# A change to a kernel

A Trainium2 kernel in Tile for eight cores. Each change is traced through the code before it is run; then its result is given, and at the end why.

## The inputs

From the reference program:

~~~python
D_MODEL = 1024
BATCH = 1
SEQ = 512
DEPTH = 1
EPS = 1e-6
POOL_WINDOWS = (2, 4, 8, 16)
POOL_GROUPS = 4
POOL_WIDTH = D_MODEL // 2
POOL_GROUP_DIM = POOL_WIDTH // POOL_GROUPS
DN_HEADS = 8
DN_HEAD_DIM = 128
DN_WIDTH = DN_HEADS * DN_HEAD_DIM
CONV_WIDTH = 4
CHUNK = 64
PEER_HEADS = 8
N_KEYS = 128
N_EXPERTS = N_KEYS * N_KEYS
PEER_TOPK = 16
PEER_HALF = 128
PEER_QUERY_DIM = 2 * PEER_HALF
PEER_BLOCK = 64
SPLIT_POINTS = (
    POOL_WIDTH,
    POOL_WIDTH + 3 * DN_WIDTH,
    POOL_WIDTH + 4 * DN_WIDTH,
    POOL_WIDTH + 4 * DN_WIDTH + DN_HEADS,
    POOL_WIDTH + 4 * DN_WIDTH + 2 * DN_HEADS,
    POOL_WIDTH + 4 * DN_WIDTH + 2 * DN_HEADS + D_MODEL,
)
IN_COLS = POOL_WIDTH + 4 * DN_WIDTH + 2 * DN_HEADS + 2 * D_MODEL
kernel_name = "hybrid_pool_deltanet_peer_block"
_drawn_inputs = setup_float32
def setup_float32(seed: int = 0) -> dict:
    key = jax.random.key(0)
    ks = jax.random.split(key, 20)
    f32 = jnp.float32
    def nrm(k, shape, scale):
        return scale * jax.random.normal(k, shape, f32)
    def gain(k, shape):
        return 1.0 + 0.05 * jax.random.normal(k, shape, f32)
    dt = jnp.exp(jax.random.uniform(ks[7], (DEPTH, DN_HEADS), f32, math.log(1e-3), math.log(1e-1)))
    dt_bias = dt + jnp.log(-jnp.expm1(-dt))
    a_log = jnp.log(jax.random.uniform(ks[8], (DEPTH, DN_HEADS), f32, 1.0, 16.0))
    return {
        "x": jax.random.normal(ks[0], (BATCH, SEQ, D_MODEL), f32),
        "mix_norm_w": gain(ks[1], (DEPTH, D_MODEL)),
        "w_in": nrm(ks[2], (DEPTH, D_MODEL, IN_COLS), D_MODEL ** -0.5),
        "pool_w": nrm(ks[3], (DEPTH, POOL_GROUPS, POOL_GROUP_DIM, POOL_GROUP_DIM), POOL_GROUP_DIM ** -0.5),
        "pool_scale": 1.0 + 0.1 * jax.random.normal(ks[4], (DEPTH, POOL_WIDTH), f32),
        "conv_w": nrm(ks[5], (DEPTH, CONV_WIDTH, 3 * DN_WIDTH), CONV_WIDTH ** -0.5),
        "a_log": a_log,
        "dt_bias": dt_bias,
        "dn_norm_w": gain(ks[6], (DEPTH, DN_HEAD_DIM)),
        "w_pool_up": nrm(ks[9], (DEPTH, POOL_WIDTH, D_MODEL), POOL_WIDTH ** -0.5),
        "w_dn_up": nrm(ks[10], (DEPTH, DN_WIDTH, D_MODEL), DN_WIDTH ** -0.5),
        "w_mix_out": nrm(ks[11], (DEPTH, D_MODEL, D_MODEL), D_MODEL ** -0.5),
        "ffn_norm_w": gain(ks[12], (DEPTH, D_MODEL)),
        "peer_w_query": nrm(ks[13], (DEPTH, D_MODEL, PEER_HEADS * PEER_QUERY_DIM), D_MODEL ** -0.5),
        "peer_keys_1": nrm(ks[14], (DEPTH, PEER_HEADS, N_KEYS, PEER_HALF), PEER_HALF ** -0.5),
        "peer_keys_2": nrm(ks[15], (DEPTH, PEER_HEADS, N_KEYS, PEER_HALF), PEER_HALF ** -0.5),
        "peer_down": nrm(ks[16], (DEPTH, N_EXPERTS, D_MODEL), D_MODEL ** -0.5),
        "peer_up": nrm(ks[17], (DEPTH, N_EXPERTS, D_MODEL), PEER_HEADS ** -0.5),
        "final_norm_w": gain(ks[18], (D_MODEL,)),
    }
def setup_float32(seed=0):
    import zlib
    import numpy as np
    out = dict(_drawn_inputs(seed))
    spreads = {}
    factors = {}
    for name, (base, spread) in spreads.items():
        noise = np.random.default_rng([zlib.crc32(name.encode()), seed]).standard_normal(out[name].shape)
        drawn = base * np.exp(spread * noise) if base else spread * noise
        out[name] = __import__('jax').numpy.asarray(drawn.astype(out[name].dtype))
    for name, factor in factors.items():
        out[name] = (out[name] * factor).astype(out[name].dtype)
    return out
def setup_inputs():
    return {k: jnp.asarray(v).astype(jnp.bfloat16) for k, v in setup_float32(0).items()}
~~~

## The kernel

This version passes the check below. Parts that the changes do not touch are left out, as marked.

~~~python
from collections import deque
import ml_dtypes
import numpy as np
import concourse.bass as bass
import concourse.tile as tile
from concourse import mybir
from concourse.kernels.custom_comms.mesh import tile_mesh_einops_device
F32 = mybir.dt.float32
BF = mybir.dt.bfloat16
U32 = mybir.dt.uint32
ALU = mybir.AluOpType
ACT = mybir.ActivationFunctionType
AX = mybir.AxisListType
ET = mybir.EngineType
NC = 8
GROUPS = [list(range(NC))]
T = 512
D = 1024
TO = T // NC
EPS = 1e-6
NEG = -3.0e38
RECTS = ((0, 1, 16), (1, 1, 8), (2, 2, 5), (4, 4, 3), (8, 8, 1))
NCAND = sum(n * m for _, n, m in RECTS)
LEVELS = (2, 4, 8, 16, 32, 64, 128)
def input_shard_spec():
    return {}
def const_tables():
    i = np.arange(128)
    def bd(b):
        return (i[:, None] // b == i[None, :] // b).astype(np.float32)
# ... lines 31 to 46 left out
def kernel(tc: tile.TileContext, ins: dict, outs: list) -> None:
    with tc.manual_schedule(engines={ET.PE, ET.Activation, ET.DVE}):
        body(tc, ins, outs)
def body(tc, ins, outs):
# ... lines 51 to 53 left out
    V, S, G, PE = nc.vector, nc.scalar, nc.gpsimd, nc.tensor
# ... lines 55 to 62 left out
    with tc.tile_pool(name="cst", bufs=1) as cst, \
         tc.tile_pool(name="ps", bufs=5, space=bass.MemoryType.PSUM) as psp, \
         tc.tile_pool(name="ps2", bufs=3, space=bass.MemoryType.PSUM) as psq:
        def pst(shape=(128, 512), dt=F32):
            return psp.tile(list(shape), dt, name="ps", tag="ps")
        s2 = tc.tile_pool(name="s2", bufs=1, side="right")
        s2p = s2.__enter__()
        e1_cm = tc.tile_pool(name="e1", bufs=1, side="right")
        e1 = e1_cm.__enter__()
        sw = tc.tile_pool(name="sw", bufs=1, side="right")
        swp = sw.__enter__()
        ep_cm = tc.tile_pool(name="ep", bufs=1)
        ep = ep_cm.__enter__()
        ident = cst.tile([128, 128], BF, name="ident")
        ones_b = cst.tile([128, 512], BF, name="ones_b")
        ones_m = ones_b[:, 0:128]
        V.memset(ones_b[:], 1.0)
        rows = e1.tile([8, 128], BF, name="rows")
        rowc = e1.tile([12, 128], BF, name="rowc")
        rows2 = e1.tile([21, 128], BF, name="rows2")
        x_sb = e1.tile([128, 4, D], BF, name="x_sb", tag="x_sb")
        wh = {key: e1.tile([128, 8, n], BF, name="wh", tag=f"wh{key}")
              for key, n in (("K", 128), ("V", 128), ("Q", 128), ("Z", 128), ("0", 128), ("1", 128), ("P", 66))}
        adt = ep.tile([128, 2], BF, name="adt")
# ... lines 87 to 90 left out
        with tc.manual_schedule(engines={ET.Pool}):
# ... lines 92 to 96 left out
            Pz = ep.tile([128, 7, 4, 64], F32, name="Pz")
        S.preload_act_table_set("natural_log_exp_and_others")
        HB = 512
        def ldw(key, c, o=0, n=128):
            nc.sync.dma_start(out=wh[key][:, :, o:o + n], in_=w_in[:, :, bass.ds(c, n)])
# ... lines 102 to 105 left out
        cf = ep.tile([128, 2, 128], F32, name="cf")
# ... lines 107 to 111 left out
        mk = ep.tile([128, 7, 128], BF, name="mk")
# ... lines 113 to 117 left out
        ptab = ep.tile([128, 3, 128], BF, name="ptab")
# ... lines 119 to 123 left out
        downT = cst.tile([128, 8, 16, 128], BF, name="downT")
        hT = cst.tile([128, 8, TO], F32, name="hT")
        x2h = [cst.tile([128, 8, 4, TO], BF, name=f"x2{h}") for h in range(2)]
        xn2h = [cst.tile([128, 4, TO], BF, name=f"xn2{h}") for h in range(2)]
        def x2k(k):
            return x2h[k // 4][:, :, k % 4, :]
        eps_t = cst.tile([128, 1], F32, name="eps_t")
        epq = cst.tile([128, 1], F32, name="epq")
        e16 = cst.tile([128, 1], F32, name="e16")
        wq = cst.tile([128, 8, 256], BF, name="wq")
        keysT = cst.tile([128, 2, 128], BF, name="keysT")
        sel = cst.tile([128, TO], BF, name="sel")
# ... lines 136 to 138 left out
        TT = [ep.tile([128, 384], BF, name=f"TT{n}") for n in range(4)]
        Tm = [t_[:, 0:128] for t_ in TT]
        Tt = [t_[:, 128:256] for t_ in TT]
        dnup = swp.tile([128, 8, D], BF, name="dnup")
        plup = swp.tile([128, 4, D], BF, name="plup")
        plw = swp.tile([64, 8, 128], BF, name="plw")
        mixw = swp.tile([128, 8, D], BF, name="mixw")
        xo = s2p.tile([TO, D], BF, name="xo")
        kst = s2p.tile([128, 2, 128], BF, name="kst")
        dn_d = ins["peer_down"][0].rearrange("(a b) d -> a b d", b=128)
        dsts = {}
        def load_dn(q4, ap):
            nc.sync.dma_start(out=ap, in_=dn_d[:, bass.ds(pid * 16 + q4, 1), :].rearrange("a b d -> a (b d)"))
            dsts[q4] = ap
        def load_early():
            nc.sync.dma_start(out=dnup[:], in_=ins["w_dn_up"][0].rearrange("(k p) n -> p k n", p=128))
            nc.sync.dma_start(out=mixw[:], in_=ins["w_mix_out"][0].rearrange("(k p) n -> p k n", p=128))
            xa = e1.tile([128, 4, D], BF, name="xa", tag="x_sb")
            for q4 in range(4):
                load_dn(q4, xa[:, q4, :])
        def load_wq():
            V.memset(wq[0:1, 0, 0:2], 0.0)
            nc.sync.dma_start(out=wq[:], in_=ins["peer_w_query"][0].rearrange("(k p) n -> p k n", p=128)[:, :, bass.ds(pid * 256, 256)])
        def load_wh(keys):
            for key in keys:
                t_ = e1.tile([128, 8, 128], BF, name="xw", tag=f"wh{key}")
                V.memset(t_[0:1, 0, 0:2], 0.0)
                load_dn(4 + "KQVZ01".index(key), t_[:].rearrange("p k c -> p (k c)"))
# ... lines 167 to 174 left out
        def bg(n, engs="VA", pool="q", lag=1):
            for u in range(n):
                if nxt_unit[0] >= 32:
                    break
                q4, hh = divmod(nxt_unit[0], 2)
                dst = dsts[q4]
                if pool[u % len(pool)] == "q":
                    p = psq.tile([128, 4, 128], BF, name="psd", tag="psd")
                else:
                    p = pst([128, 4, 128], BF)
                for k in range(4):
                    kk = 4 * hh + k
                    PE.transpose(p[:, k, :], dst[:, kk * 128:(kk + 1) * 128], ident[:])
                def evac(e, p=p, q4=q4, hh=hh):
                    (V.tensor_copy if e == "V" else S.copy)(downT[:, 4 * hh:4 * hh + 4, q4, :], p[:])
                pend.append((evac, engs[nxt_unit[0] % len(engs)]))
                nxt_unit[0] += 1
                while len(pend) > lag:
                    f, e = pend.popleft()
                    f(e)
        def bg_flush():
            while pend:
                f, e = pend.popleft()
                f(e)
        def warm(n, pool="q"):
            for _ in range(n):
                p = pst() if pool == "p" else psq.tile([128, 512], F32, name="psd", tag="psd")
                PE.matmul(p[:], ones_m, ones_b[:], start=True, stop=True)
        vecs = e1.tile([128, 8], F32, name="vecs")
        vecc = e1.tile([128, 12], F32, name="vecc")
        vec2 = cst.tile([128, 21], F32, name="vec2")
        ss1 = e1.tile([128, 4], F32, name="ss1")
        rs1 = e1.tile([128, 4], F32, name="rs1")
        mh = ep.tile([128, 4], F32, name="mh")
        V.memset(mh[:], -0.5)
        xT = ep.tile([128, 8, T], BF, name="xT")
        pre = ep.tile([128, 3, T + 4], BF, name="pre")
        V.memset(pre[:, :, 0:4], 0.0)
        bin1 = ep.tile([128, 8, 3, TO], BF, name="bin1")
        bout1 = s2p.tile([128, 8, 3, TO], BF, name="bout1")
        V.memset(bin1[64:128, :, 2, :], 0.0)
        def ssq(i, a):
            junk = ep.tile([128, D], BF, name="junk", tag="scr", bufs=2)
            if a:
                act(junk[:], x_sb[:, i, :], ACT.Square, accum_out=ss1[:, i:i + 1])
            else:
                V.scalar_tensor_tensor(junk[:], x_sb[:, i, :], 1.0, x_sb[:, i, :], ALU.mult, ALU.mult,
                                       accum_out=ss1[:, i:i + 1])
        xb = {}
        def xtr(i):
            half, i2 = divmod(i, 2)
            for kk in range(2):
                if i2 == 0:
                    xb[half, kk] = pst([128, 4, 256], BF)
                for k in range(4):
                    PE.transpose(xb[half, kk][:, k, i2 * 128:(i2 + 1) * 128],
                                 x_sb[:, i, (4 * kk + k) * 128:(4 * kk + k + 1) * 128], ident[:])
        def xevac(half, engs="VAVAVAVA", o=0):
            for e, kx in zip(engs, (0, 4, 1, 5, 2, 6, 3, 7)[o:]):
                dst = xT[:, kx, half * 256:(half + 1) * 256]
                src = xb[half, kx // 4][:, kx % 4, :]
                if e == "V":
                    V.tensor_scalar(dst, src, vecs[:, kx:kx + 1], None, ALU.mult)
                else:
                    act(dst, src, ACT.Copy, scale=vecs[:, kx:kx + 1])
        def rows_t(src, n, dst):
            p = psq.tile([128, n], BF, name="psd", tag="psd")
            PE.transpose(p[:], src[:], ident[:n, :n])
            V.tensor_copy(dst[:], p[:])
        def rs_of(i, n=1):
            act(rs1[:, i:i + n], ss1[:, i:i + n], ACT.Ln, scale=1.0 / D, bias=eps_t[:])
            act(rs1[:, i:i + n], rs1[:, i:i + n], ACT.Exp, scale=-0.5)
        def scale_x(i, eng):
            eng.tensor_scalar(x_sb[:, i, :], x_sb[:, i, :], rs1[:, i:i + 1], 0.0, ALU.mult, ALU.add)
# ... lines 249 to 271 left out
        diag = ep.tile([128, 12, 128], BF, name="diag")
        def build_diag(j, eng):
            eng.tensor_tensor(diag[:, 4 * j:4 * j + 4, :], ident[:].unsqueeze(1).to_broadcast([128, 4, 128]),
                              vecc[:, 4 * j:4 * j + 4].unsqueeze(2).to_broadcast([128, 4, 128]), ALU.mult)
# ... lines 276 to 278 left out
        def pba_mm(n):
            for k in range(8):
                PE.matmul(pba[:, n, :], xT[:, k, n * 128:(n + 1) * 128], wh["P"][:, k, :], start=k == 0, stop=k == 7)
        def proj_half(key, wkey, h, pool=None):
            if h == 0:
                bag[key] = pst([128, T]) if pool else psq.tile([128, T], F32, name="psd", tag="psd")
            ts = slice(256 * h, 256 * h + 256)
            for k in range(8):
                PE.matmul(bag[key][:, ts], wh[wkey][:, k, :], xT[:, k, ts], start=k == 0, stop=k == 7)
        def proj_items(key, wkey, pool=None):
            def one(k):
                if k == 0:
                    bag[key] = pst([128, T]) if pool else psq.tile([128, T], F32, name="psd", tag="psd")
                PE.matmul(bag[key][:], wh[wkey][:, k, :], xT[:, k, :], start=k == 0, stop=k == 7)
            return [lambda k=k: one(k) for k in range(8)]
        def conv_items(key, j, pool=None):
            def one(t):
                if t == 0:
                    bag[key] = pst([128, T]) if pool else psq.tile([128, T], F32, name="psd", tag="psd")
                PE.matmul(bag[key][:], diag[:, 4 * j + t, :], pre[:, j, 1 + t:1 + t + T], start=t == 0, stop=t == 3)
            return [lambda t=t: one(t) for t in range(4)]
        def run(fs):
            for f in fs:
                f()
# ... lines 303 to 311 left out
        adf = ep.tile([128, 2], F32, name="adf")
        plT = ep.tile([128, 4, 64], BF, name="plT")
        beta = ep.tile([128, 4], F32, name="beta")
        al = ep.tile([128, 4], F32, name="al")
        ab = ep.tile([128, 4], F32, name="ab")
        gg = ep.tile([128, 4], F32, name="gg")
        ea = ep.tile([128, 1], F32, name="ea")
# ... lines 319 to 327 left out
        def evac_pre(j, p):
            V.tensor_copy(pre[:, j, 4:], p[:])
        def f2(name):
            return ep.tile([128, T], F32, name=name, tag="f2", bufs=4)
        def tanh_half(p):
            th = f2("th")
            act(th[:], p[:], ACT.Tanh, scale=0.5)
            return th
        QT = ep.tile([128, T], BF, name="QT")
        KT = ep.tile([128, T], BF, name="KT")
        VT = ep.tile([128, T], BF, name="VT")
# ... lines 339 to 351 left out
        pgc = psq.tile([128, 4], F32, name="psd", tag="psd")
# ... lines 353 to 358 left out
        ngc = ep.tile([128, 4], F32, name="ngc")
# ... lines 360 to 362 left out
        Eb = ep.tile([128, T], BF, name="Eb")
# ... lines 364 to 366 left out
        egc = ep.tile([128, T], BF, name="egc")
        glast = ep.tile([128, 4], F32, name="glast")
        sqk = ep.tile([128, T], BF, name="sqk", tag="sq", bufs=2)
# ... lines 370 to 381 left out
        def m4(a):
            return a.unsqueeze(1).to_broadcast([128, 4, 128])
        def v4(a):
            return a.rearrange("p (n c) -> p n c", c=128)
        Lt = ep.tile([128, T], BF, name="Lt")
        Lof = ep.tile([128, 7, T], BF, name="Lof")
        ksum = ep.tile([128, 4], F32, name="ksum")
        r2k = ep.tile([128, 4], F32, name="r2k")
        nb2 = ep.tile([128, 4], F32, name="nb2")
        rk = ep.tile([128, 4], F32, name="rk")
        vsc = ep.tile([128, 4], F32, name="vsc")
# ... lines 393 to 396 left out
        def lof(eng, li):
            eng.tensor_tensor(v4(Lof[:, li, :]), v4(Lt[:]), m4(mk[:, li, :]), ALU.mult)
# ... lines 399 to 406 left out
        def pe_item(f):
            work.append((True, f))
        def x_item(f):
            work.append((False, f))
        def fill(n):
            while work and (n > 0 or not work[0][0]):
                is_pe, f = work.popleft()
                f()
                n -= is_pe
        Pb = Pz[:].rearrange("p a b c -> p (a b c)").bitcast(BF).rearrange("p (a b c) -> p a b c", a=7, b=4)
        bank = {}
        def half(a, par, w):
            return a.rearrange("p (g two w) -> p g two w", two=2, w=w)[:, :, par, :]
        def both(n, w):
            a = TT[n][:, 0:2 * (128 + w)].rearrange("p (a c) -> p a c", a=2)[:, :, 0:128]
            return a.rearrange("p a (g two w) -> p a g two w", two=2, w=w)[:, :, :, 0, :]
        def first(li, pair):
            w, last = LEVELS[li] // 2, li == len(LEVELS) - 1
            for n in pair:
                bank[n] = pst([128, 256])
                PE.matmul(bank[n][:, 0:64], Lof[:, li, n * 128:(n + 1) * 128], half(Tm[n], 0, w), start=True, stop=True)
            for n in pair:
                dst = half(Pb[:, li, n, :], 0, w)
                src = bank[n][:, 0:64].rearrange("p (g w) -> p g w", w=w)
                if n < 2:
                    V.tensor_scalar(dst, src, nb2[:, n:n + 1], None, ALU.mult)
                else:
                    act(dst, src, ACT.Copy, scale=nb2[:, n:n + 1])
# ... lines 435 to 457 left out
        QD = ep.tile([128, T], BF, name="QD")
        At = ep.tile([128, T], BF, name="At")
        Kd = ep.tile([128, T], BF, name="Kd")
        Kb = ep.tile([128, T], BF, name="Kb")
        Vb = ep.tile([128, T], BF, name="Vb")
        kd = ep.tile([128, 4], F32, name="kd")
        be = ep.tile([128, 4], F32, name="be")
        egl = ep.tile([128, 4], F32, name="egl")
        sqq = ep.tile([128, T], BF, name="sqq", tag="sq", bufs=2)
        zz = ep.tile([128, T], BF, name="zz")
        og = ep.tile([128, T], BF, name="og")
        xoT = s2p.tile([128, 8, TO], BF, name="xoT")
        def f_small():
            act(be[:], ngc[:], ACT.Exp, scale=-1.0)
            act(egl[:], glast[:], ACT.Exp)
            V.tensor_tensor(be[:], be[:], nb2[:], ALU.mult)
            V.tensor_tensor(kd[:], glast[:], ngc[:], ALU.add)
            act(kd[:], kd[:], ACT.Exp)
        def psq_tr(key, src, p=None):
            bag[key] = p = p or psq.tile([128, T], BF, name="psd", tag="psd")
            for n in range(4):
                c = slice(n * 128, (n + 1) * 128)
                PE.transpose(p[:, c], src[:, c], ident[:])
        def f_q3():
            V.scalar_tensor_tensor(QT[:], bag["thq"][:], 1.0, bag["q2"][:], ALU.add, ALU.mult)
            G.tensor_tensor(QD[:], QT[:], egc[:], ALU.mult)
            G.tensor_scalar(sqq[:], QT[:], 128.0 * 128.0 * EPS, 0.0, ALU.mult, ALU.add)
            G.tensor_tensor(sqq[:], sqq[:], QT[:], ALU.mult)
        def f_v3():
            V.scalar_tensor_tensor(VT[:], bag["thv"][:], 1.0, bag["cv"][:], ALU.add, ALU.mult)
            V.scalar_tensor_tensor(vsc[:], rk[:], 0.5, beta[:], ALU.mult, ALU.mult)
        def f_vt2(n):
            c = slice(n * 128, (n + 1) * 128)
            act(Vb[:, c], bag["vt"][:, c], ACT.Copy, scale=vsc[:, n:n + 1])
        def f_kt2(n):
            c = slice(n * 128, (n + 1) * 128)
            if n:
                act(Kb[:, c], bag["kt"][:, c], ACT.Copy, scale=be[:, n:n + 1])
            if n < 3:
                act(Kd[:, c], bag["kt"][:, c], ACT.Copy, scale=kd[:, n:n + 1])
        def f_at():
            bag["at"] = p = pst()
            for n in range(4):
                c = slice(n * 128, (n + 1) * 128)
                PE.matmul(p[:, c], KT[:, c], QT[:, c], start=True, stop=True)
        def f_at2():
            V.tensor_tensor(At[:], bag["at"][:], Eb[:], ALU.mult)
        def f_vecs():
            p = psq.tile([128, 21], BF, name="psd", tag="psd")
            PE.transpose(p[:], rows2[:], ident[:21, :21])
            V.tensor_copy(vec2[:], p[:])
            V.tensor_scalar(vec2[:, W2:W2 + 8], vec2[:, W2:W2 + 8], 0.5, None, ALU.mult)
            V.tensor_scalar(vec2[:, DNW:DNW + 1], vec2[:, DNW:DNW + 1], 0.5, None, ALU.mult)
        def f_gate(j):
            act(bin1[:, :, j, :], bag[f"g{j}"][:].rearrange("p (s t) -> p s t", s=8), ACT.Tanh, scale=0.5)
        def f_pool():
            bag["pool"] = p = pst([64, T])
            for n in range(4):
                c = slice(n * 128, (n + 1) * 128)
                PE.matmul(p[:, c], plT[:, n, :], ptab[:, min(n, 1), :], start=True, stop=n == 0)
                if n:
                    PE.matmul(p[:, c], plT[:, n - 1, :], ptab[:, 2, :], start=False, stop=True)
        def f_zz():
            V.scalar_tensor_tensor(zz[:], bag["thz"][:], 1.0, bag["z"][:], ALU.add, ALU.mult)
        def f_xo():
            pxo = psq.tile([128, 8, TO], BF, name="psd", tag="psd")
            for k in range(8):
                PE.transpose(pxo[:, k, :], xo[:, k * 128:(k + 1) * 128], ident[:TO, :TO])
            V.tensor_scalar(xoT[:], pxo[:], 2.0, None, ALU.mult)
        def f_keys():
            pkt = psq.tile([128, 2, 128], BF, name="psd", tag="psd")
            for half_ in range(2):
                PE.transpose(pkt[:, half_, :], kst[:, half_, :], ident[:])
            S.copy(keysT[:], pkt[:])
        def seq(pes, xs):
            xs = dict(xs)
            for i, f in enumerate(pes):
                pe_item(f)
                if i in xs:
                    x_item(xs[i])
        def later(f, *a):
            return lambda: f(*a)
        seq(vi[4:8], {0: f_small})
        x_item(lambda: evac_pre(2, bag["v"]))
        pe_item(lambda: psq_tr("kt", KT))
        seq(conv_items("q2", 0), {})
        x_item(lambda: bag.update(thq=tanh_half(bag["q2"])))
        seq(proj_items("z", "Z"), {0: later(f_kt2, 0), 1: f_q3, 2: later(f_kt2, 1), 4: later(f_kt2, 2), 6: later(f_kt2, 3)})
        seq(conv_items("cv", 2), {0: lambda: bag.update(thz=tanh_half(bag["z"])), 2: f_zz})
        pe_item(f_at)
        x_item(lambda: bag.update(thv=tanh_half(bag["cv"])))
        pe_item(f_pool)
        x_item(f_at2)
        g0, g1 = proj_items("g0", "0"), proj_items("g1", "1")
        x_item(f_v3)
        seq(g0[0:2], {0: lambda: S.copy(bin1[0:64, :, 2, :], bag["pool"][:].rearrange("p (s t) -> p s t", s=8))})
        pe_item(lambda: psq_tr("vt", VT, pst((128, T), BF)))
        seq(g0[2:8], {n: later(f_vt2, n) for n in range(4)})
        pe_item(f_vecs)
        seq(g1, {0: later(f_gate, 0)})
        x_item(later(f_gate, 1))
        PA, PB = (0, 2), (1, 3)
        for li in range(len(LEVELS)):
            first(li, PA)
            if li:
                second(li - 1, PB)
            if li < 1:
                lof(V, li + 1)
            fill(2)
            second(li, PA)
            first(li, PB)
            fill(2)
        second(len(LEVELS) - 1, PB)
        Wt = [None] * 4
        for n in range(1, 4):
            c = slice(n * 128, (n + 1) * 128)
            pw = pst([128, 128])
            PE.matmul(pw[:], Kb[:, c], Tt[n], start=True, stop=True)
            t_ = ep.tile([128, 128], BF, name="Wt", tag=f"Wt{n}")
            act(t_[:], pw[:], ACT.Copy)
            Wt[n] = t_
        St = ep.tile([128, 128], F32, name="St")
        Sb = None
        oS = ep.tile([128, T], F32, name="oS")
        osq = ep.tile([128, T], BF, name="osq", tag="sq2", bufs=1)
        rob = ep.tile([128, T], BF, name="rob", tag="sq3", bufs=1)
        def pv_start(n):
            p = pst([128, 128])
            PE.matmul(p[:], Tt[n], Vb[:, n * 128:(n + 1) * 128], start=True, stop=n == 0)
            return p
        def left():
            return len([1 for w_ in work if w_[0]])
        def onorm(c, part):
            if part == 0:
                bag["pn"] = pn = psq.tile([128, T], F32, name="psd", tag="psd")
                PE.matmul(pn[:, c], ones_m, sqq[:, c], start=True, stop=False)
                PE.matmul(pn[:, c], ones_m, osq[:, c], start=False, stop=True)
                return
            ro = f2("ro")
            act(ro[:, c], bag["pn"][:, c], ACT.Ln, scale=1.0 / 128, bias=epq[:])
            act(rob[:, c], ro[:, c], ACT.Exp, scale=-0.5)
        def fin(c):
            V.tensor_tensor(og[:, c], oS[:, c], rob[:, c], ALU.mult)
        def left():
            return len([1 for w_ in work if w_[0]])
        while left() > 10:
            fill(1)
        fill(0)
        pvn = pv_start(0)
        for n in range(4):
            c = slice(n * 128, (n + 1) * 128)
            po = pst([128, 128])
            if n:
                PE.matmul(pvn[:], Wt[n][:], Sb[:], start=False, stop=True)
                PE.matmul(po[:], Sb[:], QD[:, c], start=True, stop=False)
            vn = ep.tile([128, 128], BF, name="vn", tag="vn", bufs=2)
            V.tensor_copy(vn[:], pvn[:])
            if n < 3:
                pvn = pv_start(n + 1)
            if n == 2:
                load_wh("KQ")
            if n == 3:
                bg_flush()
            fill(2)
            if n == 3:
                onorm(slice(0, 384), 0)
                onorm(slice(0, 384), 1)
            if n < 3:
                pkv = pst([128, 128])
                PE.matmul(pkv[:], Kd[:, c], vn[:], start=True, stop=True)
            PE.matmul(po[:], vn[:], At[:, c], start=n == 0, stop=True)
            if n < 3:
                Sn = ep.tile([128, 128], BF, name="Sb", tag="Sb2", bufs=2)
                if n == 0:
                    V.tensor_copy(Sn[:], pkv[:])
                    S.copy(St[:], pkv[:])
                else:
                    V.scalar_tensor_tensor(Sn[:], St[:], egl[:, n:n + 1], pkv[:], ALU.mult, ALU.add)
                    V.scalar_tensor_tensor(St[:], St[:], egl[:, n:n + 1], pkv[:], ALU.mult, ALU.add)
                Sb = Sn
                act(osq[:, c], po[:], ACT.Square)
                V.scalar_tensor_tensor(oS[:, c], po[:], vec2[:, DNW:DNW + 1], zz[:, c], ALU.mult, ALU.mult)
                fill((3, 100, 0)[n])
                if n == 2:
                    bg(2, "V", "q", 9)
                if n == 1:
                    S.preload_act_table_set("natural_log_exp_and_others")
                    tile_mesh_einops_device(tc, bout1[:].rearrange("p s j t -> p s (j t)"),
                                            bin1[:].rearrange("p s j t -> p (s j t)"),
                                            rearrange="R p (S c) -> S p R c", replica_groups=GROUPS)
        ypT = s2p.tile([128, 4, TO], BF, name="ypT")
        pyp = pst([128, 4, TO])
        for g in range(4):
            for h in range(2):
                PE.matmul(pyp[:, g, :], plw[:, 2 * g + h, :], bout1[0:64, 2 * g + h, 2, :], start=h == 0, stop=h == 1)
        act(osq[:, 384:], po[:], ACT.Square)
        V.scalar_tensor_tensor(oS[:, 384:], po[:], vec2[:, DNW:DNW + 1], zz[:, 384:], ALU.mult, ALU.mult)
        onorm(slice(384, 512), 0)
        V.tensor_tensor(ypT[:], pyp[:], vec2[:, PSC:PSC + 4].unsqueeze(2).to_broadcast([128, 4, TO]), ALU.mult)
        fin(slice(0, 384))
        bg(3, "A", "p", 9)
        pya = pst([128, 8, TO])
        for m in range(8):
            for g in range(4):
                PE.matmul(pya[:, m, :], plup[:, g, m * 128:(m + 1) * 128], ypT[:, g, :], start=g == 0, stop=g == 3)
        onorm(slice(384, 512), 1)
        fin(slice(384, 512))
        load_wh("VZ01")
        load_wq()
        f_xo()
        bg_flush()
        bg(3, "A", "q", 2)
        ya = s2p.tile([128, 8, TO], F32, name="ya", tag="sf", bufs=2)
        V.scalar_tensor_tensor(ya[:], bout1[:, :, 0, :], 1.0, pya[:], ALU.add, ALU.mult)
        oT = s2p.tile([128, 8, TO], BF, name="oT")
        tile_mesh_einops_device(tc, oT[:], og[:], rearrange="R p (S c) -> S p R c", replica_groups=GROUPS)
        ep_cm.__exit__(None, None, None)
        late_cm = tc.tile_pool(name="late", bufs=1, reuse_waits="tile")
        lp = late_cm.__enter__()
        aT = lp.tile([128, 16, 4, 8, TO // 4], BF, name="aT")
        grs = [lp.tile([128, 8, 16, TO // 4], BF, name=f"gr{i}") for i in range(4)]
        def h4(a, h):
            return a[:, 4 * h:4 * h + 4]
        def load_gr(q4s):
            for q4 in q4s:
                ap = grs[(q4 - 10) // 2][:].rearrange("p r j t -> p (r j t)")[:, (q4 % 2) * D:(q4 % 2) * D + D]
                V.memset(ap[0:1, 0:2], 0.0)
                load_dn(q4, ap)
        load_gr(range(10, 13))
        yb = s2p.tile([128, 8, TO], F32, name="yb", tag="sf", bufs=2)
        mg = s2p.tile([128, 8, TO], BF, name="mg")
        for h in range(2):
            pyb = pst([128, 4, TO])
            for m in range(4 * h, 4 * h + 4):
                for k in range(8):
                    PE.matmul(pyb[:, m - 4 * h, :], dnup[:, k, m * 128:(m + 1) * 128], oT[:, k, :], start=k == 0, stop=k == 7)
            V.scalar_tensor_tensor(h4(yb, h), h4(bout1, h)[:, :, 1, :], 1.0, pyb[:], ALU.add, ALU.mult)
            V.tensor_tensor(h4(mg, h), h4(yb, h), h4(ya, h), ALU.add)
        hsq = s2p.tile([128, 8, TO], BF, name="hsq")
        hw = s2p.tile([128, 8, TO], F32, name="hw", tag="sf", bufs=2)
        phs = [pst([128, 4, TO]) for _ in range(2)]
        for h in range(2):
            PE.matmul(phs[h][:], ident[:], h4(xoT, h), start=True, stop=False)
        for kh in range(2):
            for m in range(8):
                for k in range(4 * kh, 4 * kh + 4):
                    PE.matmul(phs[m // 4][:, m % 4, :], mixw[:, k, m * 128:(m + 1) * 128], mg[:, k, :],
                              start=False, stop=k == 7 and m % 4 == 3)
        for h in range(2):
            ph = phs[h]
            act(h4(hsq, h), ph[:], ACT.Square, scale=0.5)
        for h in range(2):
            V.tensor_tensor(h4(hw, h), phs[h][:], vec2[:, W2 + 4 * h:W2 + 4 * h + 4].unsqueeze(2).to_broadcast([128, 4, TO]), ALU.mult)
        for h in range(2):
            V.tensor_scalar(h4(hT, h), phs[h][:], 0.5, None, ALU.mult)
        f_keys()
        bg_flush()
        bg(4, "VA", "pqpq", 9)
        pss = pst([128, TO])
        for k in range(8):
            PE.matmul(pss[:], ones_m, hsq[:, k, :], start=k == 0, stop=k == 7)
        r2 = s2p.tile([128, TO], F32, name="r2")
        act(r2[:], pss[:], ACT.Ln, scale=1.0 / D, bias=eps_t[:])
        act(r2[:], r2[:], ACT.Exp, scale=-0.5)
        for h in range(2):
            V.tensor_tensor(xn2h[h][:], h4(hw, h), r2[:].unsqueeze(1).to_broadcast([128, 4, TO]), ALU.mult)
        outs2 = [x2h[h][:].rearrange("p r k t -> p r (k t)") for h in range(2)]
        with tc.collective(replica_groups=GROUPS, shared_outs=outs2, sems=2) as cc:
            incs = [cc.remote_dma_broadcast_einops(outs2[h], xn2h[h][:].rearrange("p k t -> p (k t)"),
                                                   remote_sem=cc.sems[h], repeat="R p c -> S p R c") for h in range(2)]
            for h in range(2):
                cc.wait_inc(cc.sems[h], incs[h], acquire=[outs2[h]])
        S.preload_act_table_set("gelu_and_others")
        bg(7, "VAV", "qppqppp", 4)
        load_gr(range(13, 16))
        bg(7, "VAV", "qppqppp", 4)
        sw.__exit__(None, None, None)
        ub_cm = tc.tile_pool(name="ub", bufs=1, side="right", reuse_waits="tile")
        ub = ub_cm.__enter__()
        upw = ub.tile([128, 16, D], BF, name="upw")
        rt_cm = tc.tile_pool(name="rt", bufs=1, reuse_waits="tile")
        lt = rt_cm.__enter__()
        up_d = ins["peer_up"][0].rearrange("(a b) d -> a b d", b=128)
        iok = lt.tile([128, 128], U32, name="iok")
        G.iota(iok[:], pattern=[[1, 128]], base=0, channel_multiplier=0)
        iorep = lt.tile([128, 128, 16], BF, name="iorep")
        G.iota(iorep[:], pattern=[[1, 128], [0, 16]], base=0, channel_multiplier=0, allow_small_or_imprecise_dtypes=True)
        qT = lt.tile([128, 2, T], BF, name="qT")
        pq = [pst([128, 8, TO]) for _ in range(2)]
        for kh in range(2):
            for half in range(2):
                for k in range(4 * kh, 4 * kh + 4):
                    PE.matmul(pq[half][:], wq[:, k, half * 128:half * 128 + 128], x2k(k), start=k == 0, stop=k == 7)
        for half in range(2):
            p = pq[half]
            src = p[:].rearrange("p r t -> p (r t)")
            V.tensor_copy(qT[:, half, 0:256], src[:, 0:256])
            S.copy(qT[:, half, 256:], src[:, 256:])
        NP = 4
        PT = TO // NP
        dj = [0]
        gq = deque()
        cur = []
        def dsteps(n):
            for _ in range(n):
                if dj[0] >= 16:
                    return
                j = dj[0]
                if not cur:
                    cur.extend([pst([128, 8, TO]), 0])
                p, k0 = cur
                for k in range(k0, k0 + 4):
                    PE.matmul(p[:], downT[:, k, j, :], x2k(k), start=k == 0, stop=k == 7)
                    if gq:
                        if k % 2:
                            gq.popleft()()
                    elif k % 4 == 3:
                        if nxt_unit[0] < 32:
                            bg(1, "A", "q", 1)
                        else:
                            bg_flush()
                cur[1] += 4
                if cur[1] == 8:
                    act(aT[:, j].rearrange("p n r t -> p r n t"), p[:].rearrange("p r (n t) -> p r n t", n=NP), ACT.Gelu)
                    dj[0] += 1
                    cur.clear()
        def down(n=1):
            dsteps(2 * n)
        dsteps(1)
        psc = [pst([128, 4, 128]), pst([128, 4, 128])]
        for half in range(2):
            for n in range(4):
                PE.matmul(psc[half][:, n, :], qT[:, half, n * 128:(n + 1) * 128], keysT[:, half, :], start=True, stop=True)
        def load_up(q4s):
            for q4 in q4s:
                V.memset(upw[0:1, 4 * q4, 0:2], 0.0)
                nc.sync.dma_start(out=upw[:, 4 * q4:4 * q4 + 4, :], in_=up_d[:, bass.ds(pid * 16 + 4 * q4, 4), :])
        load_up(range(3))
        s_emb = lt.tile([128, 2, 4, 128], U32, name="s_emb")
        for half in range(2):
            V.scalar_tensor_tensor(s_emb[:, half, :, :], psc[half][:].bitcast(U32), 0xFFFFFF80,
                                   iok[:].unsqueeze(1).to_broadcast([128, 4, 128]), ALU.bitwise_and, ALU.bitwise_or)
        v16 = lt.tile([128, 2, 4, 16], F32, name="v16")
        tmp = lt.tile([128, 2, 4, 128], F32, name="tmp")
        sf = s_emb[:].bitcast(F32)
        for half in range(2):
            for n in range(4):
                V.max(v16[:, half, n, 0:8], sf[:, half, n, :])
            for n in range(4):
                V.match_replace(tmp[:, half, n, :], v16[:, half, n, 0:8], sf[:, half, n, :], NEG)
            for n in range(4):
                V.max(v16[:, half, n, 8:16], tmp[:, half, n, :])
        ib = lt.tile([128, 2, 4, 16], U32, name="ib")
        vm = lt.tile([128, 2, 4, 16], F32, name="vm")
        V.scalar_tensor_tensor(vm[:].rearrange("p a b c -> p (a b) c"), v16[:].rearrange("p a b c -> p (a b) c"), -0.03125,
                               v16[:].rearrange("p a b c -> p (a b) c")[:, :, 0:1].to_broadcast([128, 8, 16]),
                               ALU.add, ALU.subtract)
        vu = v16[:].bitcast(U32)
        V.tensor_scalar(ib[:, 0], vu[:, 0], 127, 7, ALU.bitwise_and, ALU.logical_shift_left)
        V.tensor_scalar(ib[:, 1], vu[:, 1], 127, 0, ALU.bitwise_and, ALU.bitwise_or)
        cand = lt.tile([128, 4, NCAND], F32, name="cand")
        cidx = lt.tile([128, 4, NCAND], U32, name="cidx")
        off = 0
        for k0, n, m in RECTS:
            def rect(a):
                return a[:, :, off:off + n * m].rearrange("p h (a b) -> p h a b", b=m)
            def fst(a):
                return a[:, 0, :, k0:k0 + n].unsqueeze(3).to_broadcast([128, 4, n, m])
            def snd(a):
                return a[:, 1, :, 0:m].unsqueeze(2).to_broadcast([128, 4, n, m])
            V.tensor_tensor(rect(cand), fst(vm), snd(vm), ALU.add)
            V.tensor_tensor(rect(cidx), fst(ib), snd(ib), ALU.bitwise_or)
            off += n * m
        V.scalar_tensor_tensor(cidx[:], cand[:].bitcast(U32), 0xFFFFC000, cidx[:], ALU.bitwise_and, ALU.bitwise_or)
        cfl = cidx[:].bitcast(F32)
        w16 = lt.tile([128, 4, 16], F32, name="w16")
        for n in range(4):
            V.max(w16[:, n, 0:8], cfl[:, n, :])
        for n in range(4):
            V.match_replace(cand[:, n, :], w16[:, n, 0:8], cfl[:, n, :], NEG)
        for n in range(4):
            V.max(w16[:, n, 8:16], cand[:, n, :])
        wu = w16[:].bitcast(U32)
        scu = lt.tile([128, 4, 16], U32, name="scu")
        V.tensor_scalar(scu[:], wu, 0xFFFFC000, 0, ALU.bitwise_and, ALU.bitwise_or)
        ii = lt.tile([128, 2, 4, 16], U32, name="ii")
        V.tensor_scalar(ii[:, 0], wu, 7, 127, ALU.logical_shift_right, ALU.bitwise_and)
        V.tensor_scalar(ii[:, 1], wu, 127, 0, ALU.bitwise_and, ALU.bitwise_or)
        r3 = lt.tile([128, 3, 4, 16], BF, name="r3")
        V.tensor_copy(r3[:, 0:2], ii[:])
        ex = lt.tile([128, 4, 16], F32, name="ex")
        zs = lt.tile([128, 4], F32, name="zs")
        down(3)
        act(ex[:], scu[:].bitcast(F32), ACT.Exp, bias=e16[:])
        S.preload_act_table_set("gelu_and_others")
        V.tensor_reduce(zs[:], ex[:], axis=AX.X, op=ALU.add)
        V.reciprocal(zs[:], zs[:])
        V.tensor_tensor(r3[:, 2], ex[:], zs[:].unsqueeze(2).to_broadcast([128, 4, 16]), ALU.mult)
        r3d = lt.tile([128, 8, 3, 16], BF, name="r3d")
        for b in range(2):
            V.tensor_copy(r3d[:, b::2], r3[:].rearrange("p a n k -> p n a k"))
        land = lt.tile([128, 8, 3, 16], BF, name="land")
        tile_mesh_einops_device(tc, land[:].rearrange("p r a k -> p r (a k)"), r3d[:].rearrange("p s a k -> p (s a k)"),
                                rearrange="R p (S c) -> S p R c", replica_groups=GROUPS)
        load_up([3])
        dsteps(5)
        landc = lt.tile([128, 3, 8, 16], BF, name="landc")
        V.tensor_copy(landc[:].rearrange("p a r k -> p r a k"), land[:])
        p3 = pst([128, 3, TO])
        for a in range(3):
            PE.matmul(p3[:, a, :], landc[:, a].rearrange("p r k -> p (r k)"), sel[:], start=True, stop=True)
        rT = lt.tile([128, 3, TO], BF, name="rT")
        V.tensor_copy(rT[:], p3[:])
        gr = []
        def mulA(pc, js):
            ap = aT[:, js[0]:js[-1] + 1, pc]
            V.tensor_tensor(ap, ap, gr[pc][:, :, js[0]:js[-1] + 1, :].rearrange("p r j t -> p j r t"), ALU.mult)
        hots = {}
        def onehots(pc):
            ts = slice(pc * PT, (pc + 1) * PT)
            o1 = lt.tile([128, 128, PT], BF, name="o1", tag="o1", bufs=2)
            o2 = lt.tile([128, 128, PT], BF, name="o2", tag="o2", bufs=2)
            def bc(a):
                return rT[:, a, ts].unsqueeze(1).to_broadcast([128, 128, PT])
            V.tensor_tensor(o1[:], iorep[:], bc(0), ALU.is_equal)
            V.tensor_tensor(o2[:], iorep[:], bc(1), ALU.is_equal)
            V.tensor_tensor(o2[:], o2[:], bc(2), ALU.mult)
            hots[pc] = (o1, o2)
        def gate_piece(pc):
            o1, o2 = hots[pc]
            gs = lt.tile([128, 128, PT], BF, name="gs", tag="gs", bufs=2)
            def group(t0):
                p = psq.tile([128, 4, 128], F32, name="psd", tag="psd")
                for t in range(4):
                    PE.matmul(p[:, t, :], o1[:, :, t0 + t], o2[:, :, t0 + t], start=True, stop=True)
                S.copy(gs[:, :, t0:t0 + 4].rearrange("p i t -> p t i"), p[:])
                if t0 + 4 == PT:
                    tile_mesh_einops_device(tc, grs[pc][:].rearrange("p r j t -> p r (j t)"),
                                            gs[:].rearrange("p i t -> p (i t)"),
                                            rearrange="R p (S c) -> S p R c", replica_groups=GROUPS)
            gr.append(grs[pc])
            gq.extend((lambda t0=t0: group(t0)) for t0 in range(0, PT, 4))
        onehots(0)
        onehots(1)
        down(2)
        for pc in range(NP):
            gate_piece(pc)
            down(1)
            if pc + 2 < NP:
                onehots(pc + 2)
        bg_flush()
        n0 = dj[0]
        for pc in range(3):
            mulA(pc, range(0, n0 // 2))
            mulA(pc, range(n0 // 2, n0))
        down(16)
        for j in range(n0, 16):
            for pc in range(3):
                mulA(pc, [j])
        S.preload_act_table_set("natural_log_exp_and_others")
        rt_cm.__exit__(None, None, None)
        l2_cm = tc.tile_pool(name="l2", bufs=1, reuse_waits="tile")
        l2 = l2_cm.__enter__()
        hf = l2.tile([128, 8, TO], F32, name="hf")
        hfw = l2.tile([128, 8, TO], F32, name="hfw")
        class Part:
            pass
        def part_new(p0, p1, tag, gs):
            q = Part()
            q.p0, q.p1, q.n, q.tp = p0, p1, p1 - p0, (p1 - p0) * PT
            q.t = slice(p0 * PT, p1 * PT)
            q.gs = gs
            q.ys = [l2.tile([128, 8, gs, q.tp], BF, name=f"ys{tag}{g}") for g in range(8 // gs)]
            q.yr = [l2.tile([128, 8, gs, q.tp], BF, name=f"yr{tag}{g}") for g in range(8 // gs)]
            q.tag = tag
            return q
        def up(q, m):
            p = pst([128, q.n, 8, PT])
            for j in range(16):
                PE.matmul(p[:], upw[:, j, m * 128:(m + 1) * 128], aT[:, j, q.p0:q.p1], start=j == 0, stop=j == 15)
            src = p[:].rearrange("p n r t -> p r n t")
            dst = q.ys[m // q.gs][:, :, m % q.gs, :].rearrange("p r (n t) -> p r n t", n=q.n)
            if m % 2:
                V.tensor_copy(dst, src)
            else:
                S.copy(dst, src)
        def send(q, g):
            tile_mesh_einops_device(tc, q.yr[g][:].rearrange("p r m t -> p r (m t)"),
                                    q.ys[g][:].rearrange("p s m t -> p (s m t)"),
                                    rearrange="R p (S c) -> S p R c", replica_groups=GROUPS)
        def reduce(q, g):
            gs = q.gs
            p = pst([128, gs, q.tp])
            for r in range(8):
                PE.matmul(p[:], ident[:], q.yr[g][:, r], start=r == 0, stop=r == 7)
            ms = slice(gs * g, gs * g + gs)
            V.tensor_tensor(hf[:, ms, q.t], p[:], hT[:, ms, q.t], ALU.add)
            if g == 0:
                q.fsq = l2.tile([128, 8, q.tp], BF, name=f"fsq{q.tag}")
            act(q.fsq[:, ms], hf[:, ms, q.t], ACT.Square)
            V.tensor_tensor(hfw[:, ms, q.t], hf[:, ms, q.t],
                            vec2[:, WF + gs * g:WF + gs * g + gs].unsqueeze(2).to_broadcast([128, gs, q.tp]), ALU.mult)
        def norm(q):
            pf = pst([128, q.tp])
            for k in range(8):
                PE.matmul(pf[:], ones_m, q.fsq[:, k, :], start=k == 0, stop=k == 7)
            rf = l2.tile([128, q.tp], F32, name=f"rf{q.tag}")
            act(rf[:], pf[:], ACT.Ln, scale=1.0 / D, bias=eps_t[:])
            act(rf[:], rf[:], ACT.Exp, scale=-0.5)
            q.of = l2.tile([128, 8, q.tp], BF, name=f"of{q.tag}")
            V.tensor_tensor(q.of[:], hfw[:, :, q.t], rf[:].unsqueeze(1).to_broadcast([128, 8, q.tp]), ALU.mult)
        def finish_part(q):
            pof = [pst([q.tp, 2, 128], BF) for _ in range(4)]
            for k in range(8):
                PE.transpose(pof[k // 2][:, k % 2, :], q.of[:, k, :], ident[:])
            oo = l2.tile([q.tp, D], BF, name=f"oo{q.tag}")
            for x in range(4):
                (S.copy if x % 2 else V.tensor_copy)(oo[:, 256 * x:256 * x + 256], pof[x][:].rearrange("p k d -> p (k d)"))
            q.oall = oall = l2.tile([q.tp, 8, D], BF, name=f"oall{q.tag}")
            tile_mesh_einops_device(tc, oall[:], oo[:], repeat="R p c -> S p R c", replica_groups=GROUPS)
        def store(q, eng):
            eng.dma_start(out=out.rearrange("(r p) d -> p r d", p=TO)[q.t], in_=q.oall[:])
        A = part_new(0, 3, "a", 4)
        B = part_new(3, 4, "b", 8)
# ... lines 982 to 1015 left out
~~~

## The check

Each version is built for the chip and then run in the instruction-level simulator with its race detector on. The run must end, and the outputs must be finite and agree with the reference within bounds. A version can fail by a data race, a semaphore race, a deadlock, NaN or inf, wrong values, a read of memory that it has not written, or a refusal by the build. The simulator fills memory that was never written with NaN and refuses most reads of bytes that still belong to an earlier tile. Tile gives a tile its slot at its first write; tiles of one tag take their slots in the order in which the code first writes them, while other ready work may be reordered; a deadlock over slots is found when the kernel is built.

## Change 1, to the kernel above

~~~diff
--- before.py
+++ after.py
@@ -666,7 +666,7 @@
         load_wq()
         f_xo()
         bg_flush()
-        bg(3, "A", "q", 2)
+        bg(3, "A", "q", 0)
         ya = s2p.tile([128, 8, TO], F32, name="ya", tag="sf", bufs=2)
         V.scalar_tensor_tensor(ya[:], bout1[:, :, 0, :], 1.0, pya[:], ALU.add, ALU.mult)
         oT = s2p.tile([128, 8, TO], BF, name="oT")
@@ -711,8 +711,7 @@
         for h in range(2):
             V.tensor_scalar(h4(hT, h), phs[h][:], 0.5, None, ALU.mult)
         f_keys()
-        bg_flush()
-        bg(4, "VA", "pqpq", 9)
+        bg(3, "VA", "pqp", 9)
         pss = pst([128, TO])
         for k in range(8):
             PE.matmul(pss[:], ones_m, hsq[:, k, :], start=k == 0, stop=k == 7)
@@ -727,10 +726,11 @@
                                                    remote_sem=cc.sems[h], repeat="R p c -> S p R c") for h in range(2)]
             for h in range(2):
                 cc.wait_inc(cc.sems[h], incs[h], acquire=[outs2[h]])
+        bg(5, "AV", "qppqp", 5)
+        load_gr(range(13, 16))
+        bg(6, "AV", "qppqpp", 5)
+        bg_flush()
         S.preload_act_table_set("gelu_and_others")
-        bg(7, "VAV", "qppqppp", 4)
-        load_gr(range(13, 16))
-        bg(7, "VAV", "qppqppp", 4)
         sw.__exit__(None, None, None)
         ub_cm = tc.tile_pool(name="ub", bufs=1, side="right", reuse_waits="tile")
         ub = ub_cm.__enter__()
~~~

### Trace

1. The hunks.
 - Hunk 1: `bg(3, "A", "q", 2)` becomes lag 0. It touches three `psd` tiles, `pend` and `downT`.
 - Hunk 2: `bg_flush()` after `f_keys()` goes, and `bg(4, "VA", "pqpq", 9)` becomes `bg(3, "VA", "pqp", 9)`. It touches tags `ps` and `psd`.
 - Hunk 3: the two `bg(7, "VAV", ..., 4)` become `bg(5, "AV", "qppqp", 5)` and `bg(6, "AV", "qppqpp", 5)` around `load_gr(range(13, 16))`. A `bg_flush()` follows, and the gelu preload comes after it.

2. Unit numbers. The printed calls give 0-1 (`bg(2, "V", "q", 9)`) and 2-4 (`bg(3, "A", "p", 9)`). Hunk 1 then takes 5-7, hunk 2 takes 8-10, and hunk 3 takes 11-15 and 16-21. Units 22-31 are left, ten instead of six, for `bg(1, "A", "q", 1)` inside `dsteps`. Lines 167 to 174 are left out; the start of `nxt_unit` at 0 is inferred from `dsts` and the limit 32.

3. Are the sources loaded under these names? Unit u reads `dsts[u // 2]`. Units 5-7 need q4 2 and 3 (`load_early`), 8-11 need 4 and 5 (`load_wh("KQ")`), 12-19 need 6-9 (`load_wh("VZ01")`), and 20-21 need 10 (`load_gr(range(10, 13))`). All four calls precede these reads. Units 26-31 need 13-15, loaded before `dsteps` begins. Every key exists and every source has its DMA before its transpose.

4. Hunk 1 with lag 0: after each append, `while len(pend) > lag` pops at once, so the order is PE transpose, ACT copy, three times. `bg_flush()` just above left `pend` empty, so nothing older is popped. ACT waits only for four transposes already written. Each `psd` tile is released by its own copy before the next needs it.

5. The removed `bg_flush()` after `f_keys()`: formerly it drained the two evacuations that lag 2 left. With lag 0 `pend` is empty there, so no evacuation is lost.

6. Can the later lags exhaust PSUM slots, with PE, ACT and DVE in program order? Hunk 2 leaves 8(p), 9(q), 10(p) pending; `pss` is a further `ps` tile, read by the Ln.
 - First call of hunk 3: 11(q) makes pend 4, 12(p) 5, and 13(p) 6, which pops 8. Then 14(q) pops 9 and 15(p) pops 10. At 14 the live `psd` tiles are 9, 11, 14: exactly three. At 13 the live `ps` tiles are 8, 10, 12, 13.
 - Second call: 16(q) has 11, 14, 16 live and pops 11. 17(p) has 12, 13, 15, 17 and pops 12. 18(p) has 13, 15, 17, 18 and pops 13. 19(q) has 14, 16, 19 and pops 14. 20(p) has 15, 17, 18, 20 and pops 15. 21(p) has 17, 18, 20, 21 and pops 16.
 - The peaks are three of three and four of five.

7. Would strict rotation change that? The `ps` order is 8, 10, `pss`, 12, 13, 15, 17, 18, 20, 21. Tile 15 takes the slot of 8, popped at 13; 17 takes that of 10, popped at 15; 20 takes that of 12, popped at 17; 21 takes that of 13, popped at 18. In `psd`, 14 takes the slot of `pkt`, read by `f_keys`; 16 takes 9's, popped at 14; 19 takes 11's, popped at 16. Each release stands before its taker.

8. Does `down` read `downT` before it is written? dstep s reads j = s // 2 and k0 = 4*(s % 2), which is unit s. Units 0-21 are flushed before dstep 0. Dstep 0 issues unit 22, and dstep 9 issues 31 with 30 evacuated; dstep 10 flushes. Before the first `gate_piece` there are 1+6+5+4 = 16 dsteps, with `gq` empty throughout. Thus units 22-31 finish before gating, and dstep 22 is far behind.

9. Can a gate exchange overwrite `grs` while transposes read it? Units 20-31 read `grs[0]` to `grs[2]`, all written by dstep 9, before any exchange into `grs`. The reads are recorded as accessors of those tiles, so the exchange's receive is ordered after them.

10. Engines and tables: evacuations read PSUM and write SBUF on VectorE or ScalarE, which the Trainium skill's "PSUM — Partial Sum Buffer" allows. The preload follows only `S.copy`; "ScalarE: Activation LUTs" puts copy in every set, so the moved switch alters no value. The later Gelu follows the preload. The removed DVE/ACT alternation only changes which engine copies. No tile is added, so space is unchanged.

11. Forecast: the riskiest new access is the longer tail, units 22-31 written inside `dsteps`. It closes because dstep s reads unit s while 0-21 are flushed and 16 dsteps precede the gates. Slot peaks fit their pools. No fault is found, so a pass is expected.

Verdict before the run: it passes the check (chance of passing: 93 in 100).

### Result

The version passed the check.

## Why change 1 passed

A near version deadlocked:

~~~text
concourse.bass_interp.DeadlockException: Deadlock detected!
Tile ps_1300 (needed by I-1305, InstMatmult from kernel.py::749) is waiting for a slot of tag 'ps' (without tag= or offset=, a tile's tag is its name) of pool 'ps' (bufs=5); all of that tag's slots are held by ps_1255, ps_1261, ps_1273, ps_1279, ps_1299.
If the tiles on a line above must be live at the same time, raise bufs= for their tag or give some of them another tag.
Core 0, ins I-1306, InstMatmult from kernel.py::749 deadlocked waiting for instruction I-1305, InstMatmult from kernel.py::749 to start in instruction I-1306
[cut]
~~~

From that version to this one:

~~~diff
--- before.py
+++ after.py
@@ -730,4 +730,5 @@
         load_gr(range(13, 16))
         bg(6, "AV", "qppqpp", 5)
+        bg_flush()
         S.preload_act_table_set("gelu_and_others")
         sw.__exit__(None, None, None)
~~~

The tight place is `pq = [pst([128, 8, TO]) for _ in range(2)]`, two tiles of a five-slot tag. After `bg(6, "AV", "qppqpp", 5)` five evacuations remain pending, units 17 to 21. Of these 17, 18, 20 and 21 hold `ps` slots and 19 holds a `psd` slot. `bg_flush()` then issues all five copies before `pq`, so the two tiles can get slots.

Without that line four `ps` slots stay held, `pq[0]` takes the fifth and `pq[1]` has none. The near run's message fits: one tile waits for tag `ps` while five tiles hold every slot. Counted down from line 730 of the near version, line 749 is the `PE.matmul` into `pq[half]`, so ps_1300 is a `pq` tile. That ps_1299 is the other one, and that the first four are units 17, 18, 20 and 21, is likely; the message names no units. The freeing copies would be issued only inside `dsteps`, after the `qT` copies that read `pq`. PE, ACT and DVE follow program order here, so neither side can move.

The rule comes from the code (`bufs=5`, `manual_schedule`) and the message. The earlier passing kernel had no flush there. Its lag 4 left units 22 to 25 pending, three of them in `ps`; three plus two is five.

On a chip. No chip run of this version is shown, and a pass in the simulator leaves that open.

The trace in hindsight. The forecast was right. Steps 6 and 7 did the slot counting, and their counts hold, but they stop at unit 21. No step adds the two `pq` tiles, so the decisive risk was closed only through the flush that step 8 uses for `downT`.

Step 10 is false in "The removed DVE/ACT alternation": "AV" indexed by `nxt_unit[0] % 2` still alternates over units 11 to 21. Step 11 is false in "the riskiest new access is the longer tail": the near run puts it at `ps` slots.

Step 3's "All four calls precede" rests on a left-out call of `load_early`, and step 2 infers the start of `nxt_unit`. The pass settles both for the simulator.

To carry over. When a change alters the lag or the mix of tags of deferred PSUM evacuations under a manual schedule, add the slots still pending at the end to the next tiles of the same tag, and find whether the freeing copies are issued before or after those tiles' readers.
